# A change to a kernel

A Trainium2 kernel in raw Bass. Each change is traced through the code before it is run; then its result is given, and at the end why.

## The inputs

From the reference program:

~~~python
D_MODEL = 1024
BATCH = 1
SEQ = 512
DEPTH = 1
CHUNK = 64
Q_BLOCK = 128
CONV_DIM = D_MODEL // 2
CONV_WIDTH = 3
N_HEADS = 8
NOPE_DIM = 64
ROPE_DIM = 32
V_DIM = 64
Q_LORA = 384
KV_LORA = 256
ROPE_THETA = 10000.0
D_FF = 2816
PLE_DIM = 256
EPS = 1e-6
QK_DIM = NOPE_DIM + ROPE_DIM
SPLIT_SIZES = (CONV_DIM, CONV_DIM, CONV_DIM, Q_LORA, KV_LORA, ROPE_DIM, D_MODEL, D_MODEL)
N_IN = CONV_DIM * 3 + Q_LORA + KV_LORA + ROPE_DIM + 2 * D_MODEL
DEPTH_2 = 2
N_MIXERS = 3
EXPAND = 2
D_INNER = EXPAND * D_MODEL
GLA_HEADS = 4
GLA_DK = D_MODEL // GLA_HEADS
GLA_DV = D_INNER // GLA_HEADS
GLA_RANK = 16
GLA_GATE_NORM = 16.0
GLA_CHUNK = 64
DSA_HEADS = 16
DSA_HEAD_DIM = D_INNER // DSA_HEADS
IDX_HEADS = 8
IDX_DIM = 64
TOPK_MAX = 256
ATTN_SCALE = DSA_HEAD_DIM ** -0.5
INDEX_SCALE = (IDX_HEADS ** -0.5) * (IDX_DIM ** -0.5)
CONV_WIDTH_2 = 31
ROPE_THETA_2 = 500000.0
DSA_ROT_DIM = DSA_HEAD_DIM // 4
IDX_ROT_DIM = IDX_DIM // 4
ALPHA = (2 * DEPTH_2) ** 0.25
NORM_EPS = 1e-5
def setup_inputs(seed=0):
    out = dict(first_inputs(seed))
    for name, value in second_inputs(seed + 1).items():
        if name != "x":
            out[name + "_2"] = value
    return out
def setup_inputs(seed=0):
    import zlib
    import numpy as np
    out = dict(_drawn_inputs(seed))
    spreads = {}
    factors = {'g_q_lat': 8.0,
     'g_kv_lat': 7.359,
     'b_ffn_conv': 7.149,
     'gla_b_a_2': 7.194,
     'gla_gn_g_2': 8.0}
    for name, (base, spread) in spreads.items():
        noise = np.random.default_rng([zlib.crc32(name.encode()), seed]).standard_normal(out[name].shape)
        drawn = base * np.exp(spread * noise) if base else spread * noise
        out[name] = __import__('jax').numpy.asarray(drawn.astype(out[name].dtype))
    for name, factor in factors.items():
        out[name] = (out[name] * factor).astype(out[name].dtype)
    return out
~~~

## The kernel

This version passes the check below. Parts that the changes do not touch are left out, as marked.

~~~python
import numpy as np
from contextlib import ExitStack
import concourse.bass as bass
from concourse import mybir
F32 = mybir.dt.float32
F32R = mybir.dt.float32r
I32 = mybir.dt.int32
U32 = mybir.dt.uint32
ACT = mybir.ActivationFunctionType
ALU = mybir.AluOpType
P = 128
T = 512
QT = T // P
D = 1024
# ... lines 15 to 19 left out
DFF = 2816
JF = DFF // P
HJ = JF // 2
# ... lines 23 to 27 left out
GH, GDK, GDV, GRANK = 4, 256, 512, 16
# ... lines 29 to 34 left out
INDEX_SCALE = (IH ** -0.5) * (ID ** -0.5)
ALPHA = 4 ** 0.25
# ... lines 37 to 42 stand in the diff
          ("gla_a", 6), ("gla", 16 * GH - 4), ("ln1", 2), ("ple2", KD),
          ("idx", 7), ("dsa", 3 * DH),
          ("ln2", 2), ("ple3", KD)]
U0 = {}
_n = 0
for _name, _count in STAGES:
    U0[_name] = _n
# ... lines 50 to 52 left out
RAW = 4
SLOTS = 2
# ... lines 55 to 62 left out
def attn_unit(name):
    return U0["attn"] + ATTN_UNITS.index(name)
# ... lines 65 to 139 left out
    def __init__(self, sem, names, n=1):
        self.sem, self.names, self.n = sem, names, n
        self.per = len(names)
        self.credit = max(self.per, 1)
        self.total = self.credit + n * self.per
        self.next = 0
    def at(self, name, i=0):
        return i * self.per + (self.credit + self.names.index(name) + 1)
    def done(self, ins, name):
        assert self.names[self.next] == name, (self.names[self.next], name)
        self.next = (self.next + 1) % self.per
        ins.then_inc(self.sem, 1)
# ... lines 152 to 156 left out
def build(nc, ins, out):
    ctx = ExitStack()
    with ctx:
        def sb(name, shape, dt):
            return ctx.enter_context(nc.sbuf_tensor(name, shape, dt))
        def sem(name):
            return ctx.enter_context(nc.semaphore(name))
        raw = sb("raw", [P, RAW, 8 * P], F32)
        w_hi = sb("w_hi", [P, SLOTS, 8, P], F32R)
        w_lo = sb("w_lo", [P, SLOTS, 8, P], F32R)
        op_hi = sb("op_hi", [P, KD, T], F32R)
        op_lo = sb("op_lo", [P, KD, T], F32R)
        h = sb("h", [P, KD, T], F32)[:, :, :]
        area = nc.alloc_sbuf_tensor_at("area", [P, 2 * KD * T], F32R, offset=nc.sbuf_base)
        eb = sb("eb", [P, 2 * KD, T], F32)
# ... lines 172 to 178 stand in the diff
        row_parts = sb("row_parts", [P, 2 * QT], F32R)[:, :]
        row_mask = sb("row_mask", [P, 2 * QT], F32)[:, 0:QT]
        ones_r = nc.alloc_sbuf_tensor_at("ones_r", [P, P], F32R, offset=nc.sbuf_base + 4 * C0["tri"])[:, :]
# ... lines 182 to 184 left out
        ps = [ctx.enter_context(nc.psum_tensor(f"bank{b}", [P, T], F32)) for b in range(8)]
        def const(name):
            width = dict(CONST_COLS)[name]
            return cst[:, C0[name]:C0[name] + width]
        def gcol(name, i):
            return gain[:, bass.ds(G0[name] + i, 1)]
        ident, ones = const("ident"), const("ones")[:, 0:P]
        rs, acc, sq = fx[:, 0, :], fx[:, 1, :], fx[:, 2, :]
        total_hi, total_lo = total[:, 2 * T:3 * T], total[:, 0:T]
        row_home = {"lat": total[:, T:2 * T], "res1": total[:, 0:T], "ln2": total[:, 0:T]}
        def pair(at, n, x=r2):
# ... lines 196 to 211 left out
        f_hi, f_lo = pair(0, HJ)
        p_hi, p_lo = pair(24, 2)
# ... lines 214 to 219 stand in the diff
        gv_hi, gv_lo = pair(8, 4)
        at_hi, at_lo = pair(16, 3)
        ga_hi, ga_lo = pair(22, 5)
        x2_hi, x2_lo = pair(0, 8)
        def oz_hi(n):
            return op_hi[:, n] if n < KD else x2_hi[:, n - KD]
# ... lines 226 to 282 left out
        early_tiles = [const("mla_bias"), const("reset"), rope_cos[:, 0, :]]
# ... lines 284 to 292 left out
        landed = [sem(f"landed{r}") for r in range(RAW)]
        hi_ready = sem("hi_ready")
        half_hi, half_ready = sem("half_hi"), sem("half_ready")
        split_ready = sem("split_ready")
        unit_done = sem("unit_done")
# ... lines 298 to 304 left out
        still_tile = r2[:, 0:P]
        v_in = [sem(f"v_in{k}") for k in range(2)]
        wi_in = sem("wi_in")
        turned_hi = sem("turned_hi")
# ... lines 309 to 314 stand in the diff
            S[name] = {"act": Steps(sem(f"act_{name}"), act, n), "dve": Steps(sem(f"dve_{name}"), dve, n),
                       "pe": Steps(sem(f"pe_{name}"), pe, n)}
        M8 = range(KD)
        stage("start", 1,
# ... lines 319 to 338 left out
        stage("wo", 1, ["ph0", "ph1"] + [f"{a}{m}" for m in range(KD - 1) for a in ("f", "sq")] + [f"sq{KD - 1}", f"f{KD - 1}"],
              ["ones", "pl0", "pl1"] + [f"v{m}" for m in range(1, KD)], [])
        stage("res1", 1, ["e0", "sqrt", "e1", "hi0", "e2", "e3", "hi1"]
              + [x for m in range(0, KD, 2) for x in ([f"hi{m}", f"hi{m + 1}"] if m else []) + [f"{a}{m + n}" for n in range(2) for a in ("k", "sq")]]
              + ["sqrt2", "row2"],
              ["rs"] + [x for m in range(0, KD, 2) for x in [f"{a}{m + n}" for n in range(2) for a in ("sc", "h")]
# ... lines 345 to 352 stand in the diff
                      + ["pl0", "pl1"], [])
                stage("down0", 2, [f"f{m}" for m in range(4)], [], [])
            else:
                stage("down1", 1, [f"sq{m}" for m in M8],
                      ["f0", "f1", "v1"] + [f"{a}{m}" for m in range(2, KD - 2) for a in "fv"] + [f"f{KD - 2}", f"v{KD - 2}", f"f{KD - 1}", f"v{KD - 1}"], [])
# ... lines 358 to 435 left out
        def ple_stage(name, t):
            first = ["g0", "g1", "hi0", "g2", "hi1", "t0", "g3", "hi2", "t1", "hi3", "t2", "t3"]
            late = [x for m in range(4, KD) for x in (f"g{m}", f"hi{m}", f"t{m}")]
# ... lines 439 to 452 left out
        for g, (n, first, end, tiles) in enumerate(index_groups()):
# ... lines 454 to 467 left out
        stage("dsa", 1, dsa_act,
              sum([dsa_slot(DSA_DVE, n) + [f"ol_{x}" for x in dsa_late(n - DH + 3)] for n in range(-3, DH)], []),
# ... lines 470 to 476 stand in the diff
        def ln_column(n):
# ... lines 478 to 492 left out
        def enter(eng, who, name, others=("act", "dve", "pe"), after=None):
            k = ORDER.index(name)
            if k:
                before = S[after or ORDER[k - 1]][who]
                eng.wait_ge(before.sem, before.total)
            mine = S[name][who]
            eng.sem_inc(mine.sem, mine.credit)
            for other in others:
                if other != who:
# ... lines 502 to 507 stand in the diff
                sp.dma_start(raw[:, r, :], ins["weights"][bass.ds(u, 1)].rearrange("a p n -> (a p) n")).then_inc(landed[r], 16)
            def load_attn(name, r):
                if name[0] == "c":
                    load_from(U0["attn"] + int(name[1:]) + NH, r)
                    return
                if name[0] == "h":
                    n = int(name[1:])
                    blocks = raw[:, r, 0:5 * P].rearrange("p (k n) -> p k n", n=P)
                    def columns(at, head, first, width, some, done):
                        source = ins["weights"][U0["attn"] + head, :, 0:5 * P].rearrange("p (k n) -> p k n", n=P)
                        sp.dma_start(blocks[:, some, at:at + width], source[:, some, first:first + width]).then_inc(done, 16)
# ... lines 519 to 532 left out
                for b in range(2):
                    o = (3 + int(name[1])) * P + b * VD
                    sp.dma_start(raw[:, r, 0:T].rearrange("p (a b n) -> p b a n", b=2, n=VD)[:, b], heads[:, b, :, o:o + VD]).then_inc(v_in[int(name[1])], 16)
            def load_dsa(u, name, r):
# ... lines 537 to 542 left out
                else:
# ... lines 544 to 546 left out
                    sp.dma_start(raw[:, r, :].rearrange("p (a n) -> p a n", a=2),
                                 ins["weights"][first:first + 2, :, o:o + 4 * P].rearrange("a p n -> p a n")).then_inc(landed[r], 16)
            def load_from(u, r):
                sp.dma_start(raw[:, r, :], ins["weights"][u]).then_inc(landed[r], 16)
            def load_rank(u, r):
                sp.dma_start(raw[0:32, r, :], ins["weights"][u, 0:32]).then_inc(landed[r], 16)
                for g in range(1, QT):
                    sp.dma_start(raw[32 * g:32 * g + 32, r, :], ins["weights"][u, 0:32]).then_inc(rank_in, 16)
            def load_index_keys(r):
# ... lines 556 to 559 left out
                sp.dma_start(blocks[:, :, 0:ID], ins["weights"][keys].rearrange("p (k n) -> p k n", n=P)[:, :, 0:ID]).then_inc(landed[r], 16)
# ... lines 561 to 573 left out
            early, late = C0["mla_bias"], C0["inv_freq"]
# ... lines 575 to 652 left out
        def _(pool):
            values = [attn_unit("V0"), attn_unit("V1")]
            pairs = [attn_unit(f"h{n}") for n in range(0, NH, 2)]
            queries = [attn_unit(f"h{n}") for n in range(1, NH, 4)]
            def missing(u):
                return sum(x % RAW == u % RAW and u > x for x in values)
# ... lines 659 to 674 left out
            def split(u, r, free, w=8 * P, at=0, done=None):
                s = r % SLOTS
                if free:
                    pool.wait_ge(unit_done, done or u - (SLOTS - 1))
                hi = w_hi[:, s].rearrange("p k n -> p (k n)")[:, at:w]
                lo = w_lo[:, s].rearrange("p k n -> p (k n)")[:, at:w]
                pool.sem_inc(pool_held, 1)
                pool.tensor_scalar(hi, raw[:, r, at:w], 1.0, 0.0, ALU.mult, ALU.add).then_inc(hi_ready, 1)
                pool.wait_ge(hi_ready, u + 1)
                pool.tensor_tensor(lo, raw[:, r, at:w], hi.bitcast(F32), ALU.subtract).then_inc(split_ready, 1)
            def split_turned_keys(u, r):
# ... lines 686 to 689 left out
                hi, both = [w[:, s].rearrange("p k n -> p (k n)") for w in (w_hi, w_lo)]
                pool.sem_inc(pool_held, 1)
                pool.tensor_scalar(hi, raw[:, r, :], 1.0, 0.0, ALU.mult, ALU.add).then_inc(hi_ready, 1)
                pool.tensor_scalar(of(both, 0), of(raw[:, r, :], 0), 1.0, 0.0, ALU.mult, ALU.add).then_inc(turned_hi, 1)
                pool.wait_ge(hi_ready, u + 1)
                pool.tensor_tensor(of(both, 1), of(raw[:, r, :], 0), of(hi.bitcast(F32), 0), ALU.subtract).then_inc(split_ready, 1)
            def split_rank_down(u, r):
                x = raw[:, r, :].rearrange("p (k n) -> p k n", n=P)[:, :, 0:32]
                hi, lo = rank_down[:, :, 0:32], rank_down[:, :, 32:64]
                pool.sem_inc(pool_held, 1)
                pool.tensor_scalar(hi, x, 1.0, 0.0, ALU.mult, ALU.add).then_inc(hi_ready, 1)
                pool.wait_ge(hi_ready, u + 1)
                pool.tensor_tensor(lo, x, hi.bitcast(F32), ALU.subtract).then_inc(split_ready, 1)
            def split_rank_up(u, r):
                pool.wait_ge(rank_in, 16 * (QT - 1))
                pool.sem_inc(pool_held, 1)
                pool.tensor_scalar(rank_up, raw[:, r, :], 1.0, 0.0, ALU.mult, ALU.add).then_inc(hi_ready, 1)
                pool.wait_ge(hi_ready, u + 1)
                rows = slice(32, 64)
                pool.tensor_tensor(rank_up[rows], raw[rows, r, :], rank_up[rows].bitcast(F32), ALU.subtract).then_inc(split_ready, 1)
                pool.wait_ge(split_ready, u + 1)
            first, rounds = -(-U0["mix"] // RAW), LOADS // RAW
            rank_round = gla_low_unit // RAW
            for u in range(first * RAW):
                r = u % RAW
                if u in values:
                    pool.wait_ge(v_in[values.index(u)], 32)
                    split(u, r, True, T)
                else:
# ... lines 719 to 721 left out
                    pool.wait_ge(landed[r], 16 * (u // RAW + 1 - missing(u)))
# ... lines 723 to 731 left out
                    split(u, r, u >= SLOTS, 5 * P if u in pairs else 3 * P if u in queries else 8 * P, 4 * P if u in halves else 0)
            def split_rounds(some):
                with pool.Fori(*some) as k:
# ... lines 735 to 741 stand in the diff
                    pool.wait_ge(S["ple1"]["dve"].sem, S["ple1"]["dve"].at("sqb"))
                    split_half(u, u % RAW)
                    split(u, u % RAW, False, at=4 * P)
# ... lines 745 to 756 left out
            for u in range(ln1_round * RAW, ln1_end * RAW):
                pool.wait_ge(landed[u % RAW], 16 * (u // RAW + 1 - missing(u)))
                split(u, u % RAW, True, at=4 * P if u == U0["ln1"] else 2 * P if u == U0["ln1"] + 1 else 0)
            split_rounds((ln1_end, rounds))
            for u in range(rounds * RAW, LOADS):
                pool.wait_ge(landed[u % RAW], 16 * (u // RAW + 1 - missing(u)))
                split(u, u % RAW, True)
        @block.tensor
        def _(pe):
            def split_mm(o, ah, al, bh, bl, start, stop, skip=False):
                pe.matmul(o, ah, bh, start=start, stop=False, skip_group_check=skip)
                pe.matmul(o, ah, bl, start=False, stop=False, skip_group_check=skip)
                return pe.matmul(o, al, bh, start=False, stop=stop, skip_group_check=skip)
# ... lines 770 to 774 left out
            def unit(u, parity, bank, xh=op_hi, xl=op_lo):
                pe.wait_ge(split_ready, u + 1)
                blocks(ps[bank][:, :], parity, [(k, k) for k in range(8)], xh, xl).then_inc(unit_done, 1)
# ... lines 778 to 788 left out
            def row(out, column, start=True):
# ... lines 790 to 828 left out
            z.done(pe.matmul(ps[4][:, :], still_tile, total_lo, start=False, stop=True), "sum")
# ... lines 830 to 848 left out
            z.done(row_spread(ps[7][:, :], "lat", still_tile), "root_q")
# ... lines 850 to 944 left out
            z.done(row_spread(ps[4][:, :], "lat", still_tile), "root_kv")
# ... lines 946 to 1039 left out
            early, late = [(k, k) for k in range(KD - 1)], [(KD - 1, KD - 1)]
# ... lines 1041 to 1065 left out
            pe.wait_ge(split_ready, U0["res1"] + 1)
# ... lines 1067 to 1073 left out
            pe.wait_ge(d.sem, d.at("rs"))
# ... lines 1075 to 1106 left out
            z.done(row_spread(ps[6][:, :], "res1", ones_r), "row2")
            blocks(ps[4][:, :], u % 2, [(KD - 1, KD - 1)], op_hi, op_lo, start=False).then_inc(unit_done, 1)
            res1_a = a
            for half in (0, 1):
                name = f"up{half}"
# ... lines 1112 to 1125 stand in the diff
                    pe.wait_ge(res1_a.sem, res1_a.at("row2"))
                    for n in range(2):
                        unit(u + 6 + n, (u + n) % 2, 6 + n)
                    for blk in range(4, HJ):
                        for n, x in enumerate("gv"):
                            pe.wait_ge(d.sem, d.at("pr" if x == "g" else "lo", blk - 4))
# ... lines 1132 to 1140 stand in the diff
                        for m2 in range(2):
                            if m2:
                                for m in (2, 3):
                                    pe.wait_ge(a.sem, a.at(f"f{m}", i - 1))
                            for v in range(3):
                                c = 3 * m2 + v
                                pe.wait_ge(split_ready, i * 6 + (U0[name] + c + 1))
                                for kb in range(8):
# ... lines 1149 to 1152 left out
                                    if m2 == 0 and n == HJ - 1:
                                        pe.wait_ge(up_d.sem, up_d.at("lo", HJ - 1))
# ... lines 1155 to 1160 left out
                else:
                    for g in range(KD // 2):
# ... lines 1163 to 1165 left out
                        for v in range(3):
                            u = U0[name] + 3 * g + v
                            pe.wait_ge(split_ready, u + 1)
# ... lines 1169 to 1175 stand in the diff
            def res_blockwise(u, a, d, embedded, columns=range(4), parts=range(2)):
                for c in columns:
# ... lines 1178 to 1198 left out
            pe.wait_ge(split_ready, U0["res2"] + 1)
# ... lines 1200 to 1208 left out
            pe.wait_ge(d.sem, d.at("rs"))
# ... lines 1210 to 1228 left out
            for half, x in enumerate(("sqa", "sqb")):
                pe.wait_ge(ple_d.sem, ple_d.at(x))
                total = column_sum(4, fx[:, 11, :], False, True, range(2 * half, 2 * half + 2))
            z.done(total, "sum")
            z.done(early_part(0, (1,)), "q0")
            pe.wait_ge(d.sem, d.at("rs"))
# ... lines 1235 to 1348 left out
            def gla_project(p, first=0, end=KD):
                oh, ol = gla_gated_out(p)
                name = "" if p == GH - 1 else f"_{p}"
                stage = S["ln1" if p == GH - 1 else "gla"]
# ... lines 1353 to 1431 left out
                pe.wait_ge(d.sem, d.at("rs"))
# ... lines 1433 to 1435 left out
            def ln_blockwise(u0, name):
                a, d = S[name]["act"], S[name]["dve"]
                n = len(ln_tiles(name))
                late = [(n - 2) % 3, (n - 1) % 3]
# ... lines 1440 to 1513 left out
            pe.wait_ge(before_a.sem, before_a.at("t1"))
# ... lines 1515 to 1687 left out
        def _(act):
            def hi(steps, name, o, i_):
                steps.done(act.activation(o, i_, ACT.Copy), name)
# ... lines 1691 to 1724 left out
            act.wait_ge(z.sem, z.at("sum"))
# ... lines 1726 to 1878 left out
            act.wait_ge(unit_done, U0["wo"])
# ... lines 1880 to 1887 left out
            for m in range(KD - 1):
                act.wait_ge(unit_done, U0["wo"] + m + 1)
                wo_out(m)
                wo_square(m)
            act.wait_ge(unit_done, U0["wo"] + KD)
# ... lines 1893 to 1897 left out
                a.done(act.activation(op_hi[:, m], res_tile(m), ACT.Copy, scale=gcol("g_ffn_pre", m)), f"hi{m}")
# ... lines 1899 to 1905 left out
            act.wait_ge(z.sem, z.at("sum"))
# ... lines 1907 to 1920 left out
            a.done(act.activation(ln_column(3), ps[5][:, 0:QT], ACT.Sqrt, bias=const("eps"), scale=1.0 / D), "sqrt2")
            act.wait_ge(z.sem, z.at("row2"))
# ... lines 1923 to 1929 stand in the diff
                        act.wait_ge(d.sem, d.at(x, i))
                        if n:
                            act.wait_ge(d.sem, d.at("pr", i - 1))
                        a.done(act.activation(fx[:, 5 + n, :], ps[banks + n][:, :], ACT.Identity, bias=gcol("b_ffn_conv", blk),
                                              scale=gcol("conv_ffn_w", blk + 4 * JF)), f"{x}0")
                        if n == 0:
                            act.wait_ge(d.sem, d.at("g2", i))
# ... lines 1937 to 1953 stand in the diff
                        for m in range(4):
                            act.wait_ge(unit_done, i * 6 + (U0[name] + 3 * (m // 2) + 2 + m % 2))
                            a.done(act.activation(fbuf[:, 4 * i + m], ps[m][:, :], ACT.Copy), f"f{m}")
                            if i == 0 and m == 2:
                                ra, rd = S["rope"]["act"], S["rope"]["dve"]
# ... lines 1959 to 1963 left out
                            elif i == 0 and m == 3:
# ... lines 1965 to 1973 stand in the diff
                        act.wait_ge(d.sem, d.at(f"f{m}"))
# ... lines 1975 to 1977 left out
            def res_root(bank):
                act.wait_ge(z.sem, z.at("sum"))
# ... lines 1980 to 2198 left out
            def layer_norm(name, n):
# ... lines 2200 to 2211 left out
                def normal(m):
                    act.wait_ge(d.sem, d.at(f"lo{m}"))
                    a.done(act.activation(h[:, m], ln_scaled(m), ACT.Identity, bias=gcol("ln_b_2", n * KD + m)), f"h{m}")
                split_p(a, *((5, p_hi, p_again) if name == "ln1" else (7,)))
                load_roots()
                act.wait_ge(d.sem, d.at("s1"))
# ... lines 2218 to 2371 left out
        def _(dve):
            def lo(steps, name, o, src, high):
                steps.done(dve.tensor_tensor(o, src, high.bitcast(F32), ALU.subtract), name)
            def mul(steps, name, o, x, y):
                steps.done(dve.tensor_tensor(o, x, y, ALU.mult), name)
            def add(steps, name, o, x, y):
                steps.done(dve.tensor_tensor(o, x, y, ALU.add), name)
            def stt(steps, name, o, x, s, y, op0, op1):
                steps.done(dve.scalar_tensor_tensor(out=o, in0=x, scalar=s, in1=y, op0=op0, op1=op1), name)
            def sync(steps, name, i=0):
                dve.wait_ge(steps.sem, steps.at(name, i))
            def at(tile, i):
                return tile[:, bass.ds(i, 1), :].rearrange("p a t -> p (a t)")
# ... lines 2385 to 2477 left out
            lat = fx[:, 3:8, :]
# ... lines 2479 to 2484 left out
            def low_part(b):
                sync(a, f"hi{b}")
                o_hi, o_lo = (qn_hi[:, b], qn_lo[:, b]) if b < 3 else (kvn_hi[:, b - 3], kvn_lo[:, b - 3])
# ... lines 2488 to 2696 left out
            def mix_column(i, m, x, gate_a, gate_b, both):
# ... lines 2698 to 2707 left out
                mixed = ps[4 * m + 3][:, :]
# ... lines 2709 to 2739 left out
                stt(d, f"lo{m}", op_lo[:, m], res_tile(m), gcol("g_ffn_pre", m), op_hi[:, m].bitcast(F32), ALU.mult, ALU.subtract)
# ... lines 2741 to 2762 left out
            row_high(d, "2", row_column(6))
            row_low(d, "2", row_column(6))
# ... lines 2765 to 2771 stand in the diff
                        blk = i + (half * HJ + n * JF)
                        dve.wait_ge(unit_done, ready[n])
                        mul(d, x, c[:, :], c[:, :], rs)
                        sync(a, f"{x}0", i)
                        stt(d, f"{x}1", y[:, 1:T], c[:, 0:T - 1], gcol("conv_ffn_w", blk + 2 * JF), y[:, 1:T], ALU.mult, ALU.add)
                        sync(d, f"{x}1", i)
                        stt(d, f"{x}2", y[:, 2:T], c[:, 0:T - 2], gcol("conv_ffn_w", blk), y[:, 2:T], ALU.mult, ALU.add)
                    sync(d, "v2", i)
                    sync(a, "ge", i)
                    prod = ps[banks + 1][:, :]
                    mul(d, "pr", prod, ps[banks][:, :], fx[:, 6, :])
                    sync(a, "hi", i)
                    lo(d, "lo", at(f_lo, i), prod, at(f_hi, i))
                if half == 0:
# ... lines 2786 to 2796 stand in the diff
                    d.done(dve.tensor_copy(pos, rope_cos[:, 1].bitcast(I32)), "pos")
                    sync(d, "pos")
                    for n in range(2):
                        d.done(dve.tensor_scalar(later_angle(n), pos, const("inv_freq")[:, 1 + n:2 + n], None, ALU.mult), f"ang{n}")
# ... lines 2801 to 2814 left out
                        sync(a, f"abs{n}")
                        d.done(dve.tensor_scalar(later_turns(n), later_turns(n), -1.0, np.pi / 2, ALU.mult, ALU.add), f"quarter{n}")
# ... lines 2817 to 2823 stand in the diff
                    def down_sum(m):
# ... lines 2825 to 3080 left out
            def layer_norm(name, k, ready, bank):
                a, d, z = enter(dve, "dve", name, ())
                total, squares, mean, spread_root = (ps[b][:, :] for b in LN_BANKS[name])
# ... lines 3084 to 3146 left out
                def low(m):
# ... lines 3148 to 3282 left out
            def dsa_mask(q, n):
                sync(z, f"s{q}_{n}")
                bias = fx[:, 3 + q, 0:P * (q + 1)] if q else const("causal")[:, T - P:T]
# ... lines 3286 to 3345 left out
def weight_units(a):
# ... lines 3347 to 3349 left out
        at = 0
# ... lines 3351 to 3359 left out
        for at, c, n in pieces:
# ... lines 3361 to 3399 left out
    for half in range(2):
        first = half * HJ
# ... lines 3402 to 3408 left out
        for m in range(0, KD, 2):
            both = np.concatenate([col(down, m * P), col(down, (m + 1) * P)], axis=1)
# ... lines 3411 to 3419 left out
    up = np.zeros((P, D), np.float32)
# ... lines 3421 to 3449 left out
    for half, heads in enumerate((range(DH // 2 + 2), range(DH // 2 + 2, DH))):
# ... lines 3451 to 3474 left out
        half = rot // 2
# ... lines 3476 to 3507 left out
~~~

## The check

Each version is built for the chip and then run in the instruction-level simulator with its race detector on. The run must end, and the outputs must be finite and agree with the reference within bounds. A version can fail by a data race, a semaphore race, a deadlock, NaN or inf, wrong values, a read of memory that it has not written, or a refusal by the build. The simulator fills memory that was never written with NaN and refuses most reads of bytes that still belong to an earlier tile. The race detector takes semaphore waits and drains, with what follows from them, as order. Queue order serves between TensorE's matmuls and transposes, except in the row-tile case below; on another engine it does not order a compute instruction's write after an earlier compute instruction's read, whatever the distance. It also counts as data races, when nothing orders them, two engines on one PSUM bank and 32-partition quadrant, reads included; two matmuls from different row tiles of one tiling mode into one bank and quadrant; and two Pool instructions in which different Q7 cores both read or both write the same 16 partitions, the cores being counted from each operand's start partition. A wait on an engine's compute instruction covers its earlier compute instructions. Most reads of SBUF or PSUM bytes last written under another tensor's name are refused, padding included.

## Change 1, to the kernel above

~~~diff
--- before.py
+++ after.py
@@ -37,6 +37,7 @@
 NORM_EPS = 1e-5
 MASKED = -1.0e30
 TAKEN = -3.0e38
+EARLY_HALF, LATE_HALF = slice(0, T // 2), slice(T // 2, T)
 STAGES = [("lat", 6), ("attn", NH - 2 + 3 * JC + 2), ("mix", 3 * KD), ("wo", KD), ("res1", 1),
           ("up0", 2 * HJ), ("down0", 12), ("up1", 2 * HJ), ("down1", 12),
           ("res2", 1), ("ple1", KD), ("res3", 1),
@@ -172,7 +173,7 @@
         ebuf = eb[:, 0:8, :]
         fbuf = eb[:, 8:16, :]
         r2 = sb("r2", [P, 32 * T], F32R)
-        total = nc.alloc_sbuf_tensor_at("total", [P, 3 * T], F32R, offset=nc.sbuf_base)
+        total = nc.alloc_sbuf_tensor_at("total", [P, 12 * T], F32R, offset=nc.sbuf_base)
         fx = sb("fx", [P, 12, T], F32)
         rope_cos = sb("rope_cos", [P, 3, T], F32)
         rope_sin = sb("rope_sin", [P, 3, T], F32)
@@ -214,6 +215,40 @@
         p_early_hi, p_early_lo = pair(0, 2)
         p_raw = [rope_cos[:, 0, :], rope_sin[:, 0, :]]
         p_again = [h[:, 0, :], rope_sin[:, 0, :]]
+        def half_tiles(x, first, n):
+            return x[:, first * T:(first + n) * T].rearrange("p (k t) -> p k t", t=T // 2)
+        def whole_tiles(x, first, n):
+            return x[:, first * T:(first + n) * T].rearrange("p (k t) -> p k t", t=T)
+        mixed_hi, mixed_lo = whole_tiles(r2, 28, 4), whole_tiles(area, 4, 4)
+        third_hi, third_lo = half_tiles(r2, 22, 2), half_tiles(total, 7, 2)
+        SEVEN = 7
+        up1_unit, up1_end = U0["up1"], U0["up1"] + 2 * HJ
+        def seven_slot(n):
+            at = (2, 3, 4, 5, 0, 1)[n % 6]
+            if at < 4:
+                s, first = at // 2, at % 2 * 4
+                return w_hi[:, s, first:first + 4], w_lo[:, s, first:first + 4]
+            first = 1 if at == 4 else 9
+            return [total[:, x * T:(x + 1) * T].rearrange("p (k n) -> p k n", n=P) for x in (first, first + 1)]
+        def seven_flat(n):
+            return [x.rearrange("p k n -> p (k n)") for x in seven_slot(n)]
+        def weight_quarter(i, row, column):
+            return raw[:, (up1_unit + 2 * i + row) % RAW, column * T:(column + 1) * T]
+        def seven_source(i, t):
+            return (weight_quarter(i, 0, 0), fx[:, 3, :], const("mla_bias"), weight_quarter(i, 0, 1), weight_quarter(i, 1, 0), const("reset"), weight_quarter(i, 1, 1))[t]
+        def seven_tokens(t, k):
+            x, some = ((op_hi[:, k], op_lo[:, k]), (op_hi[:, k], op_lo[:, k]), (mixed_hi[:, k], mixed_lo[:, k]), (op_hi[:, 4 + k], op_lo[:, 4 + k]),
+                       (third_hi[:, k], third_lo[:, k]), (op_hi[:, 4 + k], op_lo[:, 4 + k]), (mixed_hi[:, k], mixed_lo[:, k]))[t], (
+                           EARLY_HALF, LATE_HALF, EARLY_HALF, EARLY_HALF, slice(None), LATE_HALF, LATE_HALF)[t]
+            return x[0][:, some], x[1][:, some]
+        def both_bank(i):
+            return ps[2 * (i % 4) + 1]
+        def apart_bank(i):
+            return ps[2 * (i % 4)]
+        def kept_both(i):
+            return fx[:, 11 if i % 2 else 4, :]
+        def kept_late(i):
+            return fx[:, 0, LATE_HALF if i % 2 else EARLY_HALF]
         rank_up = r2[:, 8 * T:10 * T]
         rank_down = r2[:, 10 * T:11 * T].rearrange("p (k n) -> p k n", n=64)
         go_hi, go_lo = pair(0, 4)
@@ -309,6 +344,7 @@
         keys_in, queries_in = sem("keys_in"), sem("queries_in")
         rank_in = sem("rank_in")
         pool_held, dve_held = sem("pool_held"), sem("dve_held")
+        sum_ready, part_hi, part_ready, part_done = sem("sum_ready"), sem("part_hi"), sem("part_ready"), sem("part_done")
         cleared = sem("cleared")
         S = {}
         def stage(name, n, act, dve, pe):
@@ -345,8 +381,15 @@
                         + [f"lo{m}", f"lo{m + 1}"] + [f"w{n}" for n in (m - 2, m - 1) if n > 0]] + [f"w{KD - 2}", f"w{KD - 1}", "rs2", "high2", "low2", "rows2"],
               ["e0", "sum", "e1", "root", "e2", "sum2", "turn2", "row2"])
         for half in (0, 1):
-            stage(f"up{half}", HJ, ["g0", "ge", "v0", "hi"],
-                  ["g", "g1", "g2", "v", "v1", "v2", "pr", "lo"], [])
+            if half == 0:
+                stage("up0", HJ, ["g0", "ge", "v0", "hi"], ["g", "g1", "g2", "v", "v1", "v2", "pr", "lo"], [])
+                stage("norm1", 1, [f"{x}{j}" for j in range(4) for x in ("second", "third", "first", "mixed")],
+                      [f"{x}{j}" for j in range(4) for x in ("x", "y", "t3", "t1", "t2", "t4", "lsecond", "lthird", "lfirst", "lmixed")], [])
+            else:
+                stage("up1", 1, [f"{x}_{i - back}" for i in range(HJ + 1)
+                                 for x, back in (("s1", 0), ("v0", 1), ("s2", 0), ("s5", 0), ("ge", 1), ("hi", 1), ("g0", 0)) if 0 <= i - back < HJ],
+                      [f"{x}_{i - back}" for i in range(HJ + 1)
+                       for x, back in (("g1", 1), ("g2", 1), ("v1", 1), ("v2", 1), ("pr", 1), ("u", 0), ("lo", 1), ("g", 0)) if 0 <= i - back < HJ], [])
             if half == 0:
                 stage("rope", 1, ["sin0", "sin1", "abs0", "abs1", "cos0", "cos1", "ph0", "ph1"],
                       ["pos"] + [f"{x}{n}" for x in ("ang", "turn", "whole", "red1", "red2", "red3", "clip", "quarter", "sin") for n in range(2)]
@@ -470,7 +513,7 @@
               sum([dsa_slot(DSA_PE, n) for n in range(-2, DH)], []))
         ln_stage("ln2")
         ple_stage("ple3", False)
-        ORDER = ["start", "lat", "attn", "mix", "wo", "res1", "up0", "rope", "down0", "up1", "down1", "res2",
+        ORDER = ["start", "lat", "attn", "mix", "wo", "res1", "up0", "rope", "norm1", "down0", "up1", "down1", "res2",
                  "ple1", "res3", "gla_a", "gla", "ln1", "ple2", "idx", "dsa", "ln2", "ple3"]
         value_rows, weight_rows = fx[:, 2, :], fx[0:IH, 1, :]
         LN_BANKS = {"ln1": (6, 5, 4, 5), "ln2": (7, 6, 5, 4)}
@@ -502,6 +545,12 @@
                     eng.wait_ge(S[name][other].sem, S[name][other].credit)
             return S[name]["act"], S[name]["dve"], S[name]["pe"]
         block = ctx.enter_context(nc.Block())
+        def up1_landed(u):
+            values = [attn_unit("V0"), attn_unit("V1")]
+            return landed[u % RAW], 16 * (u // RAW + 1 - sum(x % RAW == u % RAW for x in values))
+        def product_done(n):
+            i, t = divmod(n, SEVEN)
+            return (part_done, (SEVEN - 1) * i + t + 1) if t < SEVEN - 1 else (unit_done, up1_unit + 2 * i + 2)
         @block.sync
         def _(sp):
             def load(u, r):
@@ -735,7 +784,26 @@
                     for r in range(RAW):
                         pool.wait_ge(landed[r], k * 16 + (16 - 16 * missing(first * RAW + r)))
                         split(k * RAW + r, r, True)
-            split_rounds((first, rank_round - 1))
+            split_rounds((first, up1_unit // RAW))
+            for u in range(up1_unit // RAW * RAW, up1_unit):
+                pool.wait_ge(landed[u % RAW], 16 * (u // RAW + 1 - missing(u)))
+                split(u, u % RAW, True)
+            for i in range(HJ):
+                for t in range(SEVEN):
+                    n = SEVEN * i + t
+                    hi, lo = seven_flat(n)
+                    pool.wait_ge(part_hi, n + 1)
+                    low = pool.tensor_tensor(lo, seven_source(i, t), hi.bitcast(F32), ALU.subtract)
+                    if t < SEVEN - 1:
+                        low.then_inc(part_ready, 1)
+                    else:
+                        low.then_inc(split_ready, 2)
+            pool.sem_inc(hi_ready, 2 * HJ)
+            for u in range(up1_end, -(-up1_end // RAW) * RAW):
+                pool.wait_ge(landed[u % RAW], 16 * (u // RAW + 1 - missing(u)))
+                pool.wait_ge(part_done, (SEVEN - 1) * (HJ - 1) + 4)
+                split(u, u % RAW, False)
+            split_rounds((-(-up1_end // RAW), rank_round - 1))
             for u in range((rank_round - 1) * RAW, (rank_round + 2) * RAW):
                 pool.wait_ge(landed[u % RAW], 16 * (u // RAW + 1 - missing(u)))
                 if u == U0["gla_a"]:
@@ -1112,14 +1180,36 @@
                 a, d, z = enter(pe, "pe", name, ())
                 u = U0[name]
                 if half:
-                    for n in range(2):
-                        unit(u + n, (u + n) % 2, 4 + n)
-                    with pe.Fori(0, (HJ - 1) // 2) as i:
-                        for e in range(2):
-                            blk = i * 2 + (1 + e)
-                            for n, x in enumerate("gv"):
-                                pe.wait_ge(d.sem, d.at("pr" if x == "g" else "lo", blk - 2))
-                                unit(blk * 2 + (u + n), (u + n) % 2, (4 if e else 6) + n)
+                    def seven(i, t, out, start=False, stop=False):
+                        hi, lo = seven_slot(SEVEN * i + t)
+                        if t < SEVEN - 1:
+                            pe.wait_ge(part_ready, (SEVEN - 1) * i + t + 1)
+                        else:
+                            pe.wait_ge(split_ready, u + 2 * i + 2)
+                        for k in range(4):
+                            x_hi, x_lo = seven_tokens(t, k)
+                            mm = split_mm(out, hi[:, k], lo[:, k], x_hi, x_lo, start and k == 0, stop and k == 3, True)
+                        if t < SEVEN - 1:
+                            mm.then_inc(part_done, 1)
+                        else:
+                            mm.then_inc(unit_done, 2)
+                    norm_d = S["norm1"]["dve"]
+                    pe.wait_ge(norm_d.sem, norm_d.total)
+                    for i in range(HJ):
+                        both, early, late = both_bank(i)[:, EARLY_HALF], apart_bank(i)[:, EARLY_HALF], apart_bank(i)[:, LATE_HALF]
+                        if i >= 4:
+                            pe.wait_ge(d.sem, d.at(f"lo_{i - 4}"))
+                        seven(i, 0, both, start=True)
+                        seven(i, 1, late, start=True)
+                        pe.wait_ge(a.sem, a.at(f"s1_{i}"))
+                        seven(i, 2, both)
+                        seven(i, 3, early)
+                        pe.wait_ge(a.sem, a.at(f"s2_{i}"))
+                        seven(i, 4, both)
+                        pe.wait_ge(a.sem, a.at(f"s5_{i}"))
+                        seven(i, 5, late, stop=True)
+                        pe.wait_ge(d.sem, d.at(f"u_{i}"))
+                        seven(i, 6, both, stop=True)
                 else:
                     pe.wait_ge(res1_a.sem, res1_a.at("sqrt2"))
                     unit(u + 5, (u + 5) % 2, 5)
@@ -1132,9 +1222,13 @@
                             unit(u + 2 * blk + n, (u + n) % 2, blk % 4 * 2 + n)
                 if half == 0:
                     enter(pe, "pe", "rope", ())
+                    enter(pe, "pe", "norm1", ())
                 name = f"down{half}"
                 up_d = S[f"up{half}"]["dve"]
-                pe.wait_ge(up_d.sem, up_d.at("lo", HJ - 2))
+                if half:
+                    pe.wait_ge(up_d.sem, up_d.at(f"lo_{HJ - 2}"))
+                else:
+                    pe.wait_ge(up_d.sem, up_d.at("lo", HJ - 2))
                 a, d, z = enter(pe, "pe", name, ())
                 if half == 0:
                     with pe.Fori(0, 2) as i:
@@ -1169,7 +1263,7 @@
                             for kb in range(min(8, 2 * HJ - 8 * v)):
                                 m, k = divmod(8 * v + kb, HJ)
                                 if g == 0 and m == 0 and k == HJ - 1:
-                                    pe.wait_ge(up_d.sem, up_d.at("lo", HJ - 1))
+                                    pe.wait_ge(up_d.sem, up_d.at(f"lo_{HJ - 1}"))
                                 mm = split_mm(ps[(2 * g + m) % 4][:, :], w_hi[:, u % 2, kb], w_lo[:, u % 2, kb],
                                               f_hi[:, k], f_lo[:, k], k == 0, k == HJ - 1)
                             mm.then_inc(unit_done, 1)
@@ -1923,7 +2017,7 @@
             hi(a, "row2", rs, ps[6][:, :])
             for half in (0, 1):
                 name = f"up{half}"
-                a, d, z = enter(act, "act", name)
+                a, d, z = enter(act, "act", name, () if half else ("act", "dve", "pe"))
                 def ffn_block(i, banks):
                     for n, x in enumerate("gv"):
                         blk = i + (half * HJ + n * JF)
@@ -1937,17 +2031,79 @@
                             a.done(act.activation(ps[banks][:, :], fx[:, 5, :], ACT.Gelu_apprx_tanh), "ge")
                     act.wait_ge(d.sem, d.at("pr", i))
                     hi(a, "hi", f_hi[:, bass.ds(i, 1), :].rearrange("p a t -> p (a t)"), ps[banks + 1][:, :])
+                def seven_high(n):
+                    if n >= SEVEN * HJ:
+                        return
+                    i, t = divmod(n, SEVEN)
+                    if n >= 6:
+                        act.wait_ge(*product_done(n - 6))
+                    elif n in (0, 1):
+                        act.wait_ge(unit_done, up1_unit - 1)
+                    elif n in (4, 5):
+                        act.wait_ge(unit_done, up1_unit)
+                    if t in (0, 3, 6):
+                        act.wait_ge(*up1_landed(up1_unit + 2 * i + t // 6))
+                    else:
+                        act.wait_ge(sum_ready, 4 * i + {1: 1, 2: 2, 4: 3, 5: 4}[t])
+                    act.activation(seven_flat(n)[0], seven_source(i, t), ACT.Copy).then_inc(part_hi, 1)
+                def seven_kept(name, i, t, o, x):
+                    act.wait_ge(*product_done(SEVEN * i + t))
+                    a.done(act.activation(o, x, ACT.Copy), f"{name}_{i}")
+                def conv_first(x, n, i):
+                    blk = i + (HJ + n * JF)
+                    a.done(act.activation(fx[:, 5 + n, :], (apart_bank(i), both_bank(i))[n][:, :], ACT.Identity, bias=gcol("b_ffn_conv", blk),
+                                          scale=gcol("conv_ffn_w", blk + 4 * JF)), f"{x}0_{i}")
+                def value_first(i):
+                    if i < 0:
+                        return
+                    act.wait_ge(*product_done(SEVEN * i + 6))
+                    if i:
+                        act.wait_ge(d.sem, d.at(f"pr_{i - 1}"))
+                    conv_first("v", 1, i)
+                def gelu(i):
+                    if i < 0:
+                        return
+                    act.wait_ge(d.sem, d.at(f"g2_{i}"))
+                    a.done(act.activation(apart_bank(i)[:, :], fx[:, 5, :], ACT.Gelu_apprx_tanh), f"ge_{i}")
+                def product_high(i):
+                    if i < 0:
+                        return
+                    act.wait_ge(d.sem, d.at(f"pr_{i}"))
+                    hi(a, f"hi_{i}", f_hi[:, i], both_bank(i)[:, :])
                 if half == 0:
                     for blk in range(HJ):
                         ffn_block(blk, blk % 4 * 2)
                 else:
-                    ffn_block(0, 4)
-                    with act.Fori(0, (HJ - 1) // 2) as i:
-                        for e in range(2):
-                            ffn_block(i * 2 + (1 + e), 4 if e else 6)
+                    for i in range(HJ):
+                        n = SEVEN * i
+                        both = both_bank(i)[:, EARLY_HALF]
+                        seven_kept("s1", i, 0, kept_both(i)[:, EARLY_HALF], both)
+                        seven_high(n + 6)
+                        value_first(i - 1)
+                        seven_high(n + 7)
+                        seven_kept("s2", i, 2, kept_both(i)[:, LATE_HALF], both)
+                        seven_high(n + 8)
+                        seven_kept("s5", i, 1, kept_late(i), apart_bank(i)[:, LATE_HALF])
+                        gelu(i - 1)
+                        seven_high(n + 9)
+                        seven_high(n + 10)
+                        product_high(i - 1)
+                        seven_high(n + 11)
+                        act.wait_ge(d.sem, d.at(f"g_{i}"))
+                        conv_first("g", 0, i)
+                        seven_high(n + 12)
+                    value_first(HJ - 1)
+                    gelu(HJ - 1)
+                    product_high(HJ - 1)
                 name = f"down{half}"
                 if half == 0:
                     enter(act, "act", "rope", ())
+                    na, nd, nz = enter(act, "act", "norm1", (), "up0")
+                    def normal_high(j):
+                        for x, ready, o, bank in (("second", "y", op_hi[:, 4 + j], ps[5][:, :]), ("third", "t3", third_hi[:, j], ps[7][:, EARLY_HALF]),
+                                                  ("first", "t1", op_hi[:, j], fx[:, 3, :]), ("mixed", "t4", mixed_hi[:, j], fx[:, 4, :])):
+                            act.wait_ge(nd.sem, nd.at(f"{ready}{j}"))
+                            hi(na, f"{x}{j}", o, bank)
                 a, d, z = enter(act, "act", name) if half else enter(act, "act", name, (), "up0")
                 if half == 0:
                     for i in range(2):
@@ -1965,9 +2121,19 @@
                                 act.wait_ge(rd.sem, rd.at("quarter1"))
                                 for n in range(2):
                                     ra.done(act.activation(rope_cos[:, 1 + n, :], later_turns(n), ACT.Sin), f"cos{n}")
+                                normal_high(0)
                             elif i and m == 0:
                                 split_p(ra, 2)
+                                normal_high(1)
+                            elif i and m < 3:
+                                normal_high(1 + m)
+                                if m == 2:
+                                    for n in range(4):
+                                        seven_high(n)
+                    for n in range(4, 6):
+                        seven_high(n)
                     act.wait_ge(ra.sem, ra.total)
+                    act.wait_ge(na.sem, na.total)
                 else:
                     load_roots()
                     for m in M8:
@@ -2765,7 +2931,39 @@
             row_rows(d, z, "2", "res1", 6)
             for half in (0, 1):
                 name = f"up{half}"
-                a, d, z = enter(dve, "dve", name)
+                a, d, z = enter(dve, "dve", name, () if half else ("act", "dve", "pe"))
+                def seven_sum(i, s):
+                    if i >= HJ:
+                        return
+                    if s == 0:
+                        dve.wait_ge(*up1_landed(up1_unit + 2 * i))
+                        dve.wait_ge(*up1_landed(up1_unit + 2 * i + 1))
+                    if s in (1, 3):
+                        dve.wait_ge(sum_ready, 4 * i + (1 if s == 1 else 2))
+                    if i and s != 2:
+                        dve.wait_ge(part_ready, (SEVEN - 1) * (i - 1) + (2, 3, None, 6)[s])
+                    o, x, y = ((fx[:, 3, :], weight_quarter(i, 1, 0), weight_quarter(i, 1, 1)), (const("mla_bias"), fx[:, 3, :], weight_quarter(i, 0, 0)),
+                               (weight_quarter(i, 1, 0), weight_quarter(i, 0, 0), weight_quarter(i, 1, 0)), (const("reset"), weight_quarter(i, 0, 1), const("mla_bias")))[s]
+                    dve.tensor_tensor(o, x, y, ALU.subtract if s else ALU.add).then_inc(sum_ready, 1)
+                def conv_rest(x, n, i):
+                    if i < 0:
+                        return
+                    c, y, blk = (apart_bank(i), both_bank(i))[n], fx[:, 5 + n, :], i + (HJ + n * JF)
+                    sync(a, f"{x}0_{i}")
+                    stt(d, f"{x}1_{i}", y[:, 1:T], c[:, 0:T - 1], gcol("conv_ffn_w", blk + 2 * JF), y[:, 1:T], ALU.mult, ALU.add)
+                    sync(d, f"{x}1_{i}")
+                    stt(d, f"{x}2_{i}", y[:, 2:T], c[:, 0:T - 2], gcol("conv_ffn_w", blk), y[:, 2:T], ALU.mult, ALU.add)
+                def gated(i):
+                    if i < 0:
+                        return
+                    sync(d, f"v2_{i}")
+                    sync(a, f"ge_{i}")
+                    mul(d, f"pr_{i}", both_bank(i)[:, :], apart_bank(i)[:, :], fx[:, 6, :])
+                def gated_low(i):
+                    if i < 0:
+                        return
+                    sync(a, f"hi_{i}")
+                    lo(d, f"lo_{i}", f_lo[:, i], both_bank(i)[:, :], f_hi[:, i])
                 def ffn_block(i, ready, banks):
                     for n, x in enumerate("gv"):
                         c, y = ps[banks + n], fx[:, 5 + n, :]
@@ -2786,11 +2984,25 @@
                     for blk in range(HJ):
                         ffn_block(blk, [U0[name] + (4 if blk < 2 else 2 * blk + n + 1) for n in range(2)], blk % 4 * 2)
                 else:
-                    ffn_block(0, [U0[name] + n + 1 for n in range(2)], 4)
-                    with dve.Fori(0, (HJ - 1) // 2) as i:
-                        for e in range(2):
-                            blk = i * 2 + (1 + e)
-                            ffn_block(blk, [blk * 2 + (U0[name] + n + 1) for n in range(2)], 4 if e else 6)
+                    for i in range(HJ):
+                        seven_sum(i + 1, 0)
+                        conv_rest("g", 0, i - 1)
+                        seven_sum(i + 1, 1)
+                        conv_rest("v", 1, i - 1)
+                        seven_sum(i + 1, 2)
+                        seven_sum(i + 1, 3)
+                        gated(i - 1)
+                        dve.wait_ge(*product_done(SEVEN * i + 4))
+                        sync(a, f"s5_{i}")
+                        add(d, f"u_{i}", both_bank(i)[:, LATE_HALF], both_bank(i)[:, EARLY_HALF], kept_late(i))
+                        gated_low(i - 1)
+                        dve.wait_ge(*product_done(SEVEN * i + 5))
+                        sync(a, f"s2_{i}")
+                        add(d, f"g_{i}", apart_bank(i)[:, :], apart_bank(i)[:, :], kept_both(i))
+                    conv_rest("g", 0, HJ - 1)
+                    conv_rest("v", 1, HJ - 1)
+                    gated(HJ - 1)
+                    gated_low(HJ - 1)
                 if half == 0:
                     a, d, z = enter(dve, "dve", "rope", ())
                     pos, magic = ps[6][:, :], 1.5 * 2 ** 23
@@ -2817,7 +3029,29 @@
                     for n in range(2):
                         sync(a, f"sin{n}")
                         d.done(dve.tensor_scalar(rope_sin[:, 1 + n, :], rope_sin[:, 1 + n, :], const("sign")[:, 1 + n:2 + n], None, ALU.mult), f"sin{n}")
+                    na, nd, nz = enter(dve, "dve", "norm1", (), "up0")
+                    def normal(j):
+                        x, y, third, mixed = fx[:, 3, :], ps[5], ps[7], fx[:, 4, :]
+                        stt(nd, f"x{j}", x[:, :], h[:, j], gcol("g_ffn_pre", j), rs, ALU.mult, ALU.mult)
+                        stt(nd, f"y{j}", y[:, :], h[:, 4 + j], gcol("g_ffn_pre", 4 + j), rs, ALU.mult, ALU.mult)
+                        sync(nd, f"y{j}")
+                        nd.done(dve.tensor_tensor(third[:, EARLY_HALF], y[:, LATE_HALF], x[:, LATE_HALF], ALU.subtract), f"t3{j}")
+                        nd.done(dve.tensor_tensor(x[:, LATE_HALF], x[:, LATE_HALF], x[:, EARLY_HALF], ALU.subtract), f"t1{j}")
+                        sync(nd, f"t1{j}")
+                        nd.done(dve.tensor_tensor(mixed[:, EARLY_HALF], y[:, LATE_HALF], x[:, LATE_HALF], ALU.subtract), f"t2{j}")
+                        sync(nd, f"t2{j}")
+                        nd.done(dve.tensor_tensor(mixed[:, LATE_HALF], y[:, EARLY_HALF], mixed[:, EARLY_HALF], ALU.subtract), f"t4{j}")
+                        for name, o_lo, src, o_hi in (("second", op_lo[:, 4 + j], y[:, :], op_hi[:, 4 + j]), ("third", third_lo[:, j], third[:, EARLY_HALF], third_hi[:, j]),
+                                                      ("first", op_lo[:, j], x[:, :], op_hi[:, j]), ("mixed", mixed_lo[:, j], mixed[:, :], mixed_hi[:, j])):
+                            sync(na, f"{name}{j}")
+                            lo(nd, f"l{name}{j}", o_lo, src, o_hi)
+                    normal(0)
                     split_p(a, d)
+                    for j in range(1, 4):
+                        normal(j)
+                    for n in range(4):
+                        seven_sum(0, n)
+                    dve.wait_ge(d.sem, d.total)
                 name = f"down{half}"
                 a, d, z = enter(dve, "dve", name)
                 if half:
~~~

### Trace

1. The hunks in order.
- Constants `EARLY_HALF, LATE_HALF` split 512 tokens into 0:256 and 256:512.
- `total` grows from 3T to 12T at the base where `fx` is allocated.
- New views: `mixed_hi` (r2 tiles 28-31), `mixed_lo` (area tiles 4-7), `third_hi` (r2 22-23), `third_lo` (total 7-8). Six seven-slots: four in `w_hi`/`w_lo`, two in total tiles 1-2 and 9-10.
- Four semaphores are added: `sum_ready`, `part_hi`, `part_ready`, `part_done`.
- Stage `norm1` is new, `up1` becomes a single pass with names per block, and ORDER gains `norm1`.
- `up1_landed` and `product_done` give wait targets.
- Pool makes low parts for 77 products.
- PE does seven products per block, in banks `both_bank` (1,3,5,7) and `apart_bank` (0,2,4,6).
- ACT makes high parts, copies s1, s2, s5 and the `norm1` high parts.
- DVE makes weight sums, u, g and the `norm1` token sums.

2. Is the algebra right? Call g weights A11, A12 and v weights A21, A22. `seven_sum` gives S1=A21+A22, S2=S1-A11, S3=A11-A21 (in place over quarter (1,0)) and S4=A12-S2. Tokens: T1 = x late - x early, T2 = y late - T1, T3 = y late - x late, mixed late = y early - T2. Products 0..6 are A11·x early, S1·T1, S2·T2, A12·y early, S3·T3, S4·y late, A22·(y early - T2). Bank `both` early passes P1, P1+S2T2 (kept as s2), then +S3T3; `u` adds s5 (S1T1) into `both` late, giving the late v output. The last product completes early v. `g` adds kept P1 to A12·y early, and s2 to S1T1+S4·y late. This is the seven-product scheme with correct signs, so values are not at fault.

3. Do the start flags lose a partial sum? `seven(i, 1, late, start=True)` clears the bits of the whole apart bank before `seven(i, 3, early)` writes its untouched half without start. By the Trainium skill's PSUM page, clear bits make that write overwrite and later ones add. The late half keeps P5 with its bit set, and product 5 adds. `both` late is written only by DVE. This closes.

4. Do slots collide? Product n uses slot n%6, and `seven_high` waits `product_done(n - 6)` for n>=6. For n=6 that is part_done 1; for n=12, (1,5)->i=0,t=6: `product_done(6)` is unit_done up1_unit+2. The last, n=76, waits for n=70, i=10,t=0: part_done 61. Pool waits part_hi n+1. PE waits part_ready 6i+t+1, or split_ready u+2i+2 at t=6. Counts agree: six part_done increments a block and two on unit_done. Slot tiles 1-2 and 9-10 stay apart from third_lo (7-8) and from fx 0, 3, 4, 5, 6, 11. Names match: slots and `third_lo` are written and read as `total`.

5. PSUM in the `norm1` stage. DVE writes `y{j}` into ps[5]: `stt(nd, f"y{j}", y[:, :], ...)`. Then `sync(nd, y{j})` and DVE reads `y[:, LATE_HALF]` for t3, later again for t2, and `y[:, EARLY_HALF]` for t4. ACT in `normal_high` takes ("second", "y", op_hi[:, 4 + j], ps[5]) after only `act.wait_ge(nd.sem, nd.at("y{j}"))`. Is there an order between ACT's read of ps[5] and DVE's t3 read of ps[5]? For j=0 ACT is released when y0 is done, the same event that releases t3. DVE's first wait on `na` is `sync(na, "second0")`, which stands after t4. ACT's next wait, on t30, follows its read. Neither engine waits for the other between y0 and these reads. Both touch bank 5 in all four quadrants. The PSUM page states that a ScalarE read against a VectorE read of one bank and quadrant collides, and the check counts reads. j=1, 2, 3 repeat the same lines. This is an unordered pair on every schedule.

6. Same-engine reuse in `normal`. `lfirst` reads fx[:, 3] on DVE, then `lmixed`, and the next `x{j+1}` writes fx[:, 3]. Between j=1 and j=2 no line waits on `nd` for lfirst. `sync(na, "mixed1")` covers ACT up to mixed1, and ACT had waited only for t41, which precedes lfirst. The check does not accept queue order for a write after an earlier read on DVE. This is a second unordered pair.

7. PSUM in `up1`, block i, n=7i. PE issues `seven(i, 2, both)` and immediately `seven(i, 3, early)`, which writes the apart bank; its only wait is part_ready 6i+4. ACT runs s1, highs n+6 and n+7, s2, high n+8, then `seven_kept("s5", i, 1, kept_late(i), apart_bank(i)[:, LATE_HALF])`, whose wait is `product_done(7i+1)`, part_done 6i+2. Does an earlier ACT wait cover product 3? High n+8 waits for product n+2; high n+9, which waits for product n+3, comes after s5. Does PE wait for s5 before product 3? `pe.wait_ge(a.sem, a.at(f"s5_{i}"))` stands before product 5. High n+3 was made in the previous block (its n'+10), or before block 0, so it does not hold product 3. With i=0: part_done 3 releases s2, product 3 is already issued, and s5 reads bank 0 while PE writes bank 0. Another halves-of-one-bank pair: disjoint columns do not help. The last block, i=10, is the same with bank 4.

8. Remaining places. `u_i` reads and writes the both bank after product 4, and PE is then in apart; product 6 waits for u. `g_i` reads apart after product 5, while PE is in both. `lo_{i-4}` guards bank reuse; it is the last DVE access of the both bank and comes after `pr`, the last of the apart bank. These close.

9. Deadlock: PE product 4 needs s2, s2 needs product 2, u needs product 4 and s5, product 6 needs u. ACT's g0 waits for `g_i`, which needs product 5 and s2. High n+12 waits for product n+6 and comes after. No cycle shows in the printed lines. The sync engine's release lines are left out.

10. Weighing: the bank 5 read pair in `norm1` comes first in program order, is independent of schedule, and is seconded by the fx[:, 3] reuse and by s5 against product 3. The values and counts hold. The forecast is a refusal by the race detector.

Verdict before the run: it fails with a data race (chance of passing: 6 in 100).

### Result

The version failed with a data race.

~~~text
PsumBankConflict: PSUM bank conflict (core 0): Activation READ(bank5) and the earlier DVE READ(bank5) both use PSUM bank 5, partitions 0-31, and nothing orders them: the earlier instruction is DVE instruction #477 and engine Activation is only synchronized with DVE instructions through #476.
Prior Instruction I-14100 : DVE TensorTensor wait:S[dve_norm1]>=42 out=[dt.float32@bank7_set:[[512, 128], [1, 256]]] in=[dt.float32@bank5_set+256:[[512, 128], [1, 256]], dt.float32@fx_set+1792:[[6144, 128], [1, 256]]] op=AluOpType.subtract  update:S[dve_norm1]++1
Current Instruction I-11191 : ACT Activation wait:S[dve_norm1]>=42 out=[dt.float32r@op_hi_set+2048:[[4096, 128], [1, 512]]] in=[dt.float32@bank5_set:[[512, 128], [1, 512]], 0, 1, 0] func=ActivationFunctionType.Copy  update:S[act_norm1]++1
~~~

## Trying a fix

Step 5 found this. Bank 5 carries `second0`, instruction I-11191, and DVE's `t30`, I-14100, both released by S[dve_norm1]>=42; the message stops at DVE #476. Steps 6 and 7 found the fx[:, 3] and `s5` faults. Three more share step 6's slip: `t1` overwrites `t3`'s source, `y{j+1}` overwrites `lsecond{j}`'s, and `seven_sum(0, 0)` overwrites `lfirst3`'s.

~~~diff
--- before.py
+++ after.py
@@ -1204,8 +1204,8 @@
                         pe.wait_ge(a.sem, a.at(f"s1_{i}"))
                         seven(i, 2, both)
+                        pe.wait_ge(a.sem, a.at(f"s5_{i}"))
                         seven(i, 3, early)
                         pe.wait_ge(a.sem, a.at(f"s2_{i}"))
                         seven(i, 4, both)
-                        pe.wait_ge(a.sem, a.at(f"s5_{i}"))
                         seven(i, 5, late, stop=True)
                         pe.wait_ge(d.sem, d.at(f"u_{i}"))
@@ -3033,8 +3033,11 @@
                     def normal(j):
                         x, y, third, mixed = fx[:, 3, :], ps[5], ps[7], fx[:, 4, :]
+                        if j:
+                            sync(nd, f"lmixed{j - 1}")
                         stt(nd, f"x{j}", x[:, :], h[:, j], gcol("g_ffn_pre", j), rs, ALU.mult, ALU.mult)
                         stt(nd, f"y{j}", y[:, :], h[:, 4 + j], gcol("g_ffn_pre", 4 + j), rs, ALU.mult, ALU.mult)
-                        sync(nd, f"y{j}")
+                        sync(na, f"second{j}")
                         nd.done(dve.tensor_tensor(third[:, EARLY_HALF], y[:, LATE_HALF], x[:, LATE_HALF], ALU.subtract), f"t3{j}")
+                        sync(nd, f"t3{j}")
                         nd.done(dve.tensor_tensor(x[:, LATE_HALF], x[:, LATE_HALF], x[:, EARLY_HALF], ALU.subtract), f"t1{j}")
                         sync(nd, f"t1{j}")
@@ -3050,4 +3053,5 @@
                     for j in range(1, 4):
                         normal(j)
+                    dve.wait_ge(nd.sem, nd.total)
                     for n in range(4):
                         seven_sum(0, n)
~~~

`second{j}` itself waits for `y{j}`, so waiting on it orders both the `y` write and ACT's read before `t3`. The other waits order DVE's reuses, and product 3 now starts after `s5`. ACT needs only products 0 to 2 of the block to reach `s5`, so no cycle appears. The main risks are left-out lines: users of `pool_held`, which the new Pool loop does not raise, the sync engine's release of raw slots, and tiles shared with `area` or `total`. Chance of passing: 66 in 100.

The patched version passed the check.

The run confirms that the patched version passes the check; it was not run on a chip. The patch cures the bank 5 pair by order. It gives up product 3 running before `s5`, and `t1`, which touches only fx, now waits for ACT's `second`. The hunks were not run apart. No run showed a refusal over `t1` behind `t3`; the wait is there because the check does not take DVE's queue order for a write after an earlier read. The risk about left-out lines was a guess, and no fault there showed.

## Why change 1 failed

The rule that decides the case stands in the check and in the Trainium skill's PSUM page: two engines may not be unordered on one bank and quadrant, reads included. Before the change there was no `norm1`. In `ffn_block` ACT's first reading of a bank waited for DVE's `g` or `v` step on it, and DVE's next reading waited for ACT's `g0` or `v0`.

A chip could be harmed too. The Trainium skill's PSUM page reports ScalarE-read against VectorE-read on one bank and quadrant raising `PSUM_COLLISION` with mostly wrong data, and two reads released by one event can overlap.

The trace in hindsight. The forecast was right. Step 5 decided it: the bank, both engines and the releasing event are those of the message.

Two further faults were named; the message covers neither, and as failures they are not run. For step 6 the patched version adds `sync(nd, f"lmixed{j - 1}")` before `x{j}`. For step 7 it has PE wait for `s5` before product 3. So the patched version has neither fault.

Step 6 stops short of three more places. `t1` overwrites the half of fx[:, 3] that `t3` reads, with no wait between them; the patched version adds `sync(nd, f"t3{j}")`. `y{j+1}` overwrites ps[5] behind `lsecond{j}`, with no wait on `nd` between j=1 and j=2; the wait for `lmixed{j - 1}` covers that too. After `normal(3)`, `seven_sum(0, 0)` writes fx[:, 3, :] with waits on `landed` alone; the patched version waits for `nd.total` first.

Step 9's deadlock check admits left-out sync-engine lines. The first run stopped on the race and did not settle it; the patched version, with one PE wait moved earlier, ran to the end.

To carry over. When a PSUM bank gets a second reader on another engine, list each reader's releasing wait: two readers released by the same write are unordered unless a further wait orders them, and on one bank and quadrant the check counts that as a race even though both only read, because the two reads can collide on a chip.
